# A change to a kernel

A Trainium2 kernel in raw Bass. Each change is traced through the code before it is run; then its result is given, and at the end why.

## The inputs

From the reference program:

~~~python
D_MODEL = 1024
BATCH = 1
SEQ = 512
DEPTH = 1
N_META = 16
HEAD_DIM = 64
N_Q_HEADS = D_MODEL // HEAD_DIM
N_KV_HEADS = N_Q_HEADS // 4
Q_PER_KV = N_Q_HEADS // N_KV_HEADS
WINDOW = 128
BLOCK = 128
ATTN_WIDTH = N_Q_HEADS * HEAD_DIM
KV_WIDTH = N_KV_HEADS * HEAD_DIM
SSM_GROUP = 16
SSM_WIDTH = D_MODEL // 2
SSM_GROUPS = SSM_WIDTH // SSM_GROUP
SSM_STATE = 64
D_FF = ((8 * D_MODEL // 3 + 255) // 256) * 256
NORM_EPS = 1e-6
NEG_INF = -1e30
SPLITS = [ATTN_WIDTH, ATTN_WIDTH + KV_WIDTH, ATTN_WIDTH + 2 * KV_WIDTH,
          ATTN_WIDTH + 2 * KV_WIDTH + SSM_WIDTH,
          ATTN_WIDTH + 2 * KV_WIDTH + SSM_WIDTH + D_MODEL]
IN_WIDTH = SPLITS[-1] + D_MODEL
DEPTH_2 = 2
CHUNK = 64
Q_BLOCK = 128
PLE_DIM = 256
MLA_HEADS = 16
MLA_Q_LORA = D_MODEL // 2
MLA_KV_LORA = D_MODEL // 4
MLA_NOPE = 128
MLA_ROPE = 64
MLA_V = 128
ROPE_THETA = 10000.0
GLA_HEADS = 4
GLA_QK = D_MODEL // 2
GLA_VD = D_MODEL
GLA_DK = GLA_QK // GLA_HEADS
GLA_DV = GLA_VD // GLA_HEADS
def setup_inputs(seed=0):
    out = dict(first_inputs(seed))
    for name, value in second_inputs(seed + 1).items():
        if name != "x":
            out[name + "_2"] = value
    return out
def setup_inputs(seed=0):
    import zlib
    import numpy as np
    out = dict(_drawn_inputs(seed))
    spreads = {}
    factors = {'ffn1_norm': 7.078,
     'mix_norm': 8.0,
     'attn_sinks': 8.0,
     'ssm_a_re': 64.0,
     'ssm_a_im': 3.994,
     'ssm_log_step': 4.087,
     'ssm_b_re': 5.618,
     'ssm_b_im': 5.635,
     'ssm_c_re': 5.594,
     'ssm_c_im': 5.57,
     'ffn2_norm': 8.0,
     'final_norm': 3.138,
     'mla_q_norm_2': 8.0,
     'mla_kv_norm_2': 8.0,
     'mla_w_uq_2': 3.306,
     'mla_w_uk_2': 3.645,
     'gla_b_a_2': 6.144,
     'gla_o_norm_2': 40.145,
     'ln1_g_2': 4.588,
     'ln1_b_2': 4.424,
     'ln2_g_2': 4.331,
     'ln2_b_2': 4.477,
     'ffn_conv_b_2': 8.0,
     'ple_b_gate_2': 64.0}
    for name, (base, spread) in spreads.items():
        noise = np.random.default_rng([zlib.crc32(name.encode()), seed]).standard_normal(out[name].shape)
        drawn = base * np.exp(spread * noise) if base else spread * noise
        out[name] = __import__('jax').numpy.asarray(drawn.astype(out[name].dtype))
    for name, factor in factors.items():
        out[name] = (out[name] * factor).astype(out[name].dtype)
    return out
~~~

## The kernel

This version passes the check below. Parts that the changes do not touch are left out, as marked.

~~~python
from contextlib import ExitStack
import concourse.bass as bass
from concourse import mybir
F32 = mybir.dt.float32
F32R = mybir.dt.float32r
I32 = mybir.dt.int32
ALU = mybir.AluOpType
ACT = mybir.ActivationFunctionType
AX = mybir.AxisListType.X
MUL, ADD, SUB = ALU.mult, ALU.add, ALU.subtract
BASE = 16640
TOP = 229344
# ... lines 13 to 18 left out
H1 = [(0, 264), (264, 264)]
# ... lines 20 to 25 left out
ALPHA = 4 ** 0.25
# ... lines 27 to 43 left out
    def up(self, *keys):
        self.n += self.step
        for k in keys:
            self.at[k] = self.n
        return self.sem, self.step
    def wait_ge(self, e, key):
        if e is COUNTING:
            return
        value = self.n if key is NOW else self.at[key]
        if value > self.seen:
            self.seen = value
            e.wait_ge(self.sem, value)
# ... lines 56 to 78 left out
class Banks:
    def __init__(self, n):
        self.of, self.freed = {}, {}
# ... lines 82 to 85 left out
    def limit(self, n, i=0):
        self.n, self.i = n, i
    def take(self, e, key, b=None):
        if b is None:
            while self.i in self.kept:
                self.i = (self.i + 1) % self.n
            b = self.i
            self.i = (self.i + 1) % self.n
        old = self.holds[b]
        if old is not None and e is not COUNTING:
            self.freed[old].wait_ge(e, ("bank", old))
        self.holds[b] = key
        self.of[key] = b
        return b
    def free(self, tally, key, *keys):
        held = key if isinstance(key, list) else [key]
        for k in held:
            self.freed[k] = tally
        return tally.up(*(("bank", k) for k in held), *keys)
# ... lines 105 to 121 left out
def weight_plan(A):
# ... lines 123 to 128 left out
        for g0, g1 in GROUPS:
# ... lines 130 to 155 left out
    ffn("f1", A["ffn2_w1"][0], "f3", A["ffn2_w3"][0], "f2", A["ffn2_w2"][0], 0)
# ... lines 157 to 171 left out
        up = A["ffn_w_up_2"][i]
# ... lines 173 to 185 left out
    while i < len(plan):
        group = {"f1": 2, "c1": 2, "gs": 3}.get(plan[i][0], 1)
# ... lines 188 to 190 left out
    for n, c in order:
        name, _, kc, _, cuts = plan[n]
# ... lines 193 to 207 left out
def program(nc, A, out):
    with ExitStack() as ctx:
        tallies = []
        def tally(name, step=1):
            tallies.append(Tally(ctx.enter_context(nc.semaphore(name)), step))
            return tallies[-1]
        def landing(name):
            return tally(name, 16)
        s_mm = tally("s_mm")
        s_whi, s_hi, s_fn, s_cp = (tally(n) for n in ("s_whi", "s_hi", "s_fn", "s_cp"))
# ... lines 218 to 224 stand in the diff
        d_mm = [landing(f"d_mm{i}") for i in range(3)]
        d_up, d_ub = ([landing(f"{n}{i}") for i in range(4)] for n in ("d_up", "d_ub"))
        d_yq, d_yl = ([landing(f"{n}{i}") for i in range(4)] for n in ("d_yq", "d_yl"))
        d_snk, d_pr, d_pc, d_inv = (landing(n) for n in ("d_snk", "d_pr", "d_pc", "d_inv"))
        d_prow, d_wa, d_wa2 = landing("d_prow"), landing("d_wa"), landing("d_wa2")
        d_out = [landing(f"d_out{i}") for i in range(3)]
        m = Sbuf(nc, BASE)
        raw = [m(f"raw{i}", [128, RAWCAP]) for i in range(NRAW)]
        uh, ul = m("uh", [128, RING], F32R), m("ul", [128, RING], F32R)
        ident = m("ident", [128, 128])
        ones = m("ones", [128, 128])
        cv = m("cv", [128, 512])
        misc = m("misc", [128, 16])
# ... lines 238 to 243 left out
        psum = ctx.enter_context(nc.psum_tensor("ps", [128, 8, 512], F32))
        bk = Banks(8)
        m1 = Sbuf(nc, PH)
        H = m1("H", [128, 8, T1])
        XH = m1("XH", [128, 8, T1], F32R)
        XL = m1("XL", [128, 8, T1], F32R)
# ... lines 250 to 259 left out
        end_f = m2.at
        m3 = Sbuf(nc, R1)
        xin = m3("xin", [128, 4, 1024])
        mid = R1 + NH * 4 * T1
        m5 = Sbuf(nc, R1 + 8 * 4 * T1)
        crow = m5("crow", [128, 2, 4, 128])
        arow = m5("arow", [32, 2, 2, 64])
        aT = m5("aT", [128, 2, 32])
        assert m5.at <= mid
# ... lines 269 to 274 stand in the diff
        sA1, sA2 = m5("sA1", [128, 32, 16]), m5("sA2", [128, 32, 16])
        assert m5.at <= end_f
        mbg = Sbuf(nc, end_f)
        bgA, bgB = mbg("bgA", [128, 576]), mbg("bgB", [128, 576])
        bgC = mbg("bgC", [128, 528])
        assert mbg.at <= PAR
        st = Sbuf(nc, mbg.at - 2112)("st", [128, 16, 32])
        mst = Sbuf(nc, mbg.at - 2112 - 2304)
        st2, sti = mst("st2", [128, 8, 32]), mst("sti", [128, 32], I32)
# ... lines 284 to 320 left out
        invr, cqv = misc[:, 5:6], misc[:, 8:12]
# ... lines 322 to 371 left out
        scr_y = nc.dram_tensor("scr_y", (4, 128, 8, 66), F32, kind="Internal").ap()
        EPS6, EPS5, SGN, NSGN = (misc[:, i:i + 1] for i in (0, 1, 2, 4))
        one = ones[:, 0:1]
        vbase = {}
        vparts = [[] for _ in range(4)]
        def rows(name, ap, tile, r0, n):
            vbase[name] = 128 * tile + r0
            vparts[tile].append((r0, n, ap))
            return r0 + n
# ... lines 381 to 388 stand in the diff
        r0 = 0
        for name, n in (("mla_q_norm", 4), ("mla_kv_norm", 2), ("gla_b_a", 4), ("gla_o_norm", 8)):
            r0 = rows(name, r8(A[name + "_2"][0]), 1, r0, n)
        r0 = rows("ssm_d", r8(A["ssm_d"][0]), 1, r0, 4)
        r0 = rows("cb", A["ffn_conv_b_2"].rearrange("l (c p) -> (l c) p", p=128), 1, r0, 88)
        cw = A["ffn_conv_w_2"].rearrange("l w (c p) -> l (w c) p", p=128)
# ... lines 395 to 402 stand in the diff
            return col(f"cw{l}", r) if r < 128 else col(f"ct{l}", r - 128)
        hb, xg = cv[:, vbase["ple_b_gate"]:vbase["ple_b_gate"] + 16], cv[:, 112:120]
        plan, units = weight_plan(A)
        final_unit = {x.load: i for i, x in enumerate(units)}
        done = {"sp": 0, "act": 0, "dve": 0, "pe": 0, "act use": 0, "dve use": 0}
        def load_of(name, nth=0):
            runs = [i for i in range(len(plan)) if plan[i][0] == name and (i == 0 or plan[i - 1][0] != name)]
            return runs[nth]
        def loads(e, upto):
            for n in range(done["sp"], min(upto, len(plan))):
                _, src, kc, cols, _ = plan[n]
                i = n % NRAW
                if n >= NRAW:
                    s_wlo.wait_ge(e, ("unit", final_unit[n - NRAW]))
                e.dma_start(raw[i][:, 0:kc * cols].rearrange("p (c n) -> p c n", c=kc), src).then_inc(*d_raw[i].up(n))
                done["sp"] = n + 1
        def halves_of(u):
            x = units[u]
            name, _, kc, cols, _ = plan[x.load]
            v = raw[x.load % NRAW][:, 0:kc * cols].rearrange("p (c n) -> p c n", c=kc)
            src = v[:, x.k0:x.k0 + x.kc, x.c0:x.c0 + x.cols]
            w = x.cols * (2 if x.rep == 2 else 1)
            hi, lo = (t[:, x.at:x.at + x.kc * w].rearrange("p (c n) -> p c n", c=x.kc) for t in (uh, ul))
            if x.rep == 1:
                parts = [(src, hi, lo)]
            elif x.rep == "heads":
                sv = src.rearrange("p c (h n) -> p c h n", h=2)
                parts = [(sv[:, :, :, n0:n1], hi[:, :, d0:d1].rearrange("p c (h n) -> p c h n", h=2),
                          lo[:, :, d0:d1].rearrange("p c (h n) -> p c h n", h=2))
                         for n0, n1, d0, d1 in ((0, 128, 0, 256), (128, 192, 256, 384))]
            else:
                parts = [(src, hi[:, :, r * x.cols:(r + 1) * x.cols], lo[:, :, r * x.cols:(r + 1) * x.cols])
                         for r in range(2)]
            return hi, lo, parts
        def feed_hi(e, name, ahead=1):
            u = done["act use"]
            assert units[u].name == name, (units[u].name, name)
            done["act use"] += 1
            ahead_hi(e, ahead)
        def ahead_hi(e, n):
            for u in range(done["act"], min(done["act use"] + n, len(units))):
                x = units[u]
                d_raw[x.load % NRAW].wait_ge(e, x.load)
                if x.over is not None:
                    s_mm.wait_ge(e, ("unit", x.over))
                for j, (src, h, _) in enumerate(halves_of(u)[2]):
                    e.copy(h, src).then_inc(*s_whi.up((u, j)))
                done["act"] = u + 1
        def feed_lo(e, name, ahead=1):
            u = done["dve use"]
            assert units[u].name == name, (units[u].name, name)
            done["dve use"] += 1
            ahead_lo(e, ahead)
        def ahead_lo(e, n):
            for u in range(done["dve"], min(done["dve use"] + n, len(units))):
                for j, (src, h, l) in enumerate(halves_of(u)[2]):
                    s_whi.wait_ge(e, (u, j))
                    e.tensor_tensor(l, src, h.bitcast(F32), SUB).then_inc(*s_wlo.up(("unit", u)))
                done["dve"] = u + 1
        def next_unit(e, name):
            u = done["pe"]
            assert units[u].name == name, (units[u].name, name)
            done["pe"] += 1
            s_wlo.wait_ge(e, ("unit", u))
            return u
        def mm3(e, o, wh, wl, xh, xl, first, last):
            e.matmul(o, wh, xh, start=first, stop=False)
            e.matmul(o, wh, xl, start=False, stop=False)
            return e.matmul(o, wl, xh, start=False, stop=last)
        def lin(e, name, X, halves, key, xs=None, cols=None, u=None, frees=True):
            if u is None:
                u = next_unit(e, name)
            hi, lo, _ = halves_of(u)
# ... lines 476 to 478 left out
            for hf, (t0, n) in enumerate(halves):
                b = bk.take(e, key + (hf,))
                for k in range(kc):
                    x = k if xs is None else xs[k]
                    s_lo.wait_ge(e, (tag, x))
                    i = mm3(e, psum[0:w1 - w0, b, 0:n], hi[:, k, w0:w1], lo[:, k, w0:w1], xh[:, x, t0:t0 + n],
                            xl[:, x, t0:t0 + n], k == 0, k == kc - 1)
                ends = [("unit", u)] if frees and hf == len(halves) - 1 else []
                i.then_inc(*s_mm.up(key + (hf,), *ends))
            return u
        def lin_piece(e, name, X, t0, n, key, bank, k0, k1):
# ... lines 490 to 494 left out
            hi, lo, _ = halves_of(u)
            for k in range(k0, k1):
                s_lo.wait_ge(e, (tag, k))
                i = mm3(e, psum[:, bk.of[key], 0:n], hi[:, k, :], lo[:, k, :], xh[:, k, t0:t0 + n],
                        xl[:, k, t0:t0 + n], k == 0, k == 7)
            if k1 == 8:
                i.then_inc(*s_mm.up(key, ("unit", u)))
        piece_of = {}
        def lin_pair(e, names, X, halves, keys):
# ... lines 504 to 509 left out
            for k in range(kc):
                s_lo.wait_ge(e, (tag, k))
                for u, key in zip(us, keys):
                    hi, lo, _ = halves_of(u)
                    for hf, (t0, n) in enumerate(halves):
                        i = mm3(e, psum[:, bk.of[key + (hf,)], 0:n], hi[:, k, :], lo[:, k, :], xh[:, k, t0:t0 + n],
                                xl[:, k, t0:t0 + n], k == 0, k == kc - 1)
                        if k == kc - 1:
                            ends = [("unit", u)] if hf == len(halves) - 1 else []
                            i.then_inc(*s_mm.up(key + (hf,), *ends))
        def lin_end(e, name, X, halves, xs, keys, between):
            us, (xh, xl, tag) = [], X
            for hf, (t0, n) in enumerate(halves):
                for j, key in enumerate(keys):
                    if hf == 0:
                        us.append(next_unit(e, name))
                    hi, lo, _ = halves_of(us[j])
                    b = bk.take(e, key + (hf,))
                    kc = units[us[j]].kc
                    for k in range(kc):
# ... lines 530 to 533 left out
                        if k == kc - 1:
                            i.then_inc(*s_mm.up(key + (hf,), *([("unit", us[j])] if hf else [])))
                        if hf:
                            between(j, k)
        def lin_start(e, names, X, halves, keys, between, more=()):
# ... lines 539 to 542 left out
            def chunk(u, key, hf, k):
                t0, n = halves[hf]
                hi, lo, _ = halves_of(u)
                i = mm3(e, psum[:, bk.of[key + (0,)], t0:t0 + n], hi[:, k, :], lo[:, k, :], xh[:, k, t0:t0 + n],
                        xl[:, k, t0:t0 + n], k == 0, k == 7)
                if hf and k == 7:
                    i.then_inc(*s_mm.up(key + (0,), ("unit", u)))
            for name, key in zip(names, keys):
                start(name, key)
            for k in range(9):
                if k < 8:
                    s_lo.wait_ge(e, (tag, k, 0))
# ... lines 555 to 562 left out
            for k in range(4):
                s_lo.wait_ge(e, (tag, k, 1))
                for u, key in us:
                    chunk(u, key, 1, k)
            s_lo.wait_ge(e, (tag, 7, 1))
# ... lines 568 to 570 left out
        def low(e, key):
            (s_pool if key in POOL_LOW else s_lo).wait_ge(e, key)
        POOL_LOW = [("xg", k) for k in range(6)]
        def lin_parts(e, name, X, keys, first, along, behind):
            us, (xh, xl, tag) = [], X
            for part in (range(first), range(first, 8)):
                for j, key in enumerate(keys):
# ... lines 578 to 580 left out
                    hi, lo, _ = halves_of(us[j])
# ... lines 582 to 587 left out
                    if part.start:
                        i.then_inc(*s_mm.up(key + (0,), ("unit", us[j])))
                        behind(j)
        def lin_late(e, name, X, halves, xs, keys, late, between=None):
            us, xh, xl, tag = [], *X
            kc = len(xs)
            for part in (range(0, kc - late), range(kc - late, kc)):
                if part.start and between:
                    between()
                for j, key in enumerate(keys):
# ... lines 598 to 601 left out
                    hi, lo, _ = halves_of(us[j])
                    for hf, (t0, n) in enumerate(halves):
                        for k in part:
                            s_lo.wait_ge(e, (tag, xs[k]))
                            i = mm3(e, psum[:, bk.of[key + (hf,)], 0:n], hi[:, k, :], lo[:, k, :],
                                    xh[:, xs[k], t0:t0 + n], xl[:, xs[k], t0:t0 + n], k == 0, k == kc - 1)
                        if part.start:
                            ends = [("unit", us[j])] if hf == len(halves) - 1 else []
                            i.then_inc(*s_mm.up(key + (hf,), *ends))
        def lin_tok(e, names, X, tiles, ncols, key):
            xh, xl, tag = X
            k0 = 0
            for ui, name in enumerate(names):
                u = next_unit(e, name)
                hi, lo, _ = halves_of(u)
                kc, over = units[u].kc, ui == len(names) - 1
                for ti, t0 in enumerate(tiles):
                    b = bk.take(e, key + (ti,)) if ui == 0 else bk.of[key + (ti,)]
                    for k in range(kc):
                        x = k0 + k
                        s_lo.wait_ge(e, (tag, x))
                        i = mm3(e, psum[:, b, 0:ncols], xh[:, x, t0:t0 + 128], xl[:, x, t0:t0 + 128], hi[:, k, 0:ncols],
                                lo[:, k, 0:ncols], ui == 0 and k == 0, over and k == kc - 1)
                    ends = [("unit", u)] if ti == len(tiles) - 1 else []
                    if over or ends:
                        i.then_inc(*s_mm.up(*([key + (ti,)] if over else []), *ends))
                k0 += kc
        def P(key, n=512, parts=slice(0, 128)):
            return psum[parts, bk.of[key], 0:n]
        def some(halves, hfs):
            return [(hf, span) for hf, span in enumerate(halves) if hfs is None or hf in hfs]
        def colsum(e, tag, parts, halves, hfs=None, bank=None):
            s_cst.wait_ge(e, "ones")
            for hf, (t0, n) in some(halves, hfs):
                b = bk.take(e, (tag, "ss", hf), bank)
                for j, (tile, what, key) in enumerate(parts):
                    what.wait_ge(e, key + (hf,))
                    i = e.matmul(psum[:, b, 0:n], ones[:, :], tile[:, t0:t0 + n], start=j == 0, stop=j == len(parts) - 1)
                i.then_inc(*s_mm.up((tag, "ss", hf)))
        def root(e, tag, halves, scale, eps, r=rbuf, hfs=None):
            s_cst.wait_ge(e, "misc")
            for hf, (t0, n) in some(halves, hfs):
                s_mm.wait_ge(e, (tag, "ss", hf))
                e.activation(r[:, t0:t0 + n], P((tag, "ss", hf), n), ACT.Sqrt, bias=eps,
                             scale=scale).then_inc(*bk.free(s_fn, (tag, "ss", hf), (tag, "rt", hf)))
        def inverse(e, tag, halves, r=rbuf, hfs=None):
# ... lines 648 to 654 left out
        def add_square(e, tag, k, span, hfs=(0,)):
            t0, n = span
            s_cst.wait_ge(e, "misc")
# ... lines 658 to 662 left out
        def scaled(tag, X, C, T, src, gname, t0=0):
            def dve_piece(e, k):
                tp = tmps[(t0 + k) % NTMP][:, 0:T]
                if k >= NTMP:
                    s_lo.wait_ge(e, (tag, k - NTMP))
                e.scalar_tensor_tensor(tp, src[:, k, 0:T], col(gname, k), rbuf[:, 0:T], MUL, MUL).then_inc(
# ... lines 669 to 671 left out
                e.tensor_tensor(X[1][:, k, 0:T], tp, X[0][:, k, 0:T].bitcast(F32), SUB).then_inc(*s_lo.up((tag, k)))
            def act(e):
                for k in range(C):
                    s_dv.wait_ge(e, (tag, "y", k))
                    e.copy(X[0][:, k, 0:T], tmps[(t0 + k) % NTMP][:, 0:T]).then_inc(*s_hi.up((tag, k)))
# ... lines 677 to 681 left out
        def gained_act(e, tag, X, k, src, gname):
            e.activation(X[0][:, k, 0:src.shape[-1]], src, ACT.Identity, scale=col(gname, k)).then_inc(
                *s_hi.up((tag, k)))
        def gained_dve(e, tag, X, k, src, gname):
            n = src.shape[-1]
            s_hi.wait_ge(e, (tag, k))
            e.scalar_tensor_tensor(X[1][:, k, 0:n], src, col(gname, k), X[0][:, k, 0:n].bitcast(F32), MUL, SUB).then_inc(
                *s_lo.up((tag, k)))
# ... lines 690 to 693 left out
            colsum(e, tag, [(accs[0], s_pool, (tag, "acc", 6)), (tmps[6], s_fn, (tag, "sq", 7))], halves)
        def rms_act(e, tag, halves, r):
            root(e, tag, halves, 1.0 / 1024, EPS6, r)
        def scale_dve(e, key, dst, r, *done):
            s_mm.wait_ge(e, key)
            e.tensor_tensor(dst, P(key, dst.shape[-1]), r, MUL).then_inc(*bk.free(s_dv, key, *done))
        X1, MIX = (XH, XL, "ffn1"), (XH, XL, "mix")
        def setup_sp(e):
            x = A["x"][0]
            for half in range(2):
                cs = slice(512 * half, 512 * half + 512)
                for i in range(4):
# ... lines 706 to 711 stand in the diff
                    e.dma_start(vrows[r:r + n, tile, :], ap).then_inc(*d_vr[tile].up("rows"))
            loads(e, 3)
            for j in range(2):
                e.dma_start(arow[:, 0, j, :], A["ssm_a_re"][0]).then_inc(*d_ar.up("a"))
                e.dma_start(arow[:, 1, j, :], A["ssm_a_im"][0]).then_inc(*d_ar.up("a"))
            ls = A["ssm_log_step"]
            e.dma_start(st[:, 0, :], bass.AP(tensor=ls.tensor, offset=ls.offset, ap=[[0, 128], [1, 32]])).then_inc(
                *d_ls.up("step"))
            br, bi = (A[n][0].rearrange("g n c -> n g c") for n in ("ssm_b_re", "ssm_b_im"))
            e.dma_start(sB1[0:64, :, :], br).then_inc(*d_sb.up("b"))
# ... lines 722 to 730 left out
        def setup_pool(e):
            e.memset(ident[:, :], 0.0).then_inc(*s_cst.up("zero"))
            s_cst.wait_ge(e, "zero")
            e.affine_select(out=ident[:, :], in_=ident[:, :], compare_op=ALU.not_equal, fill=1.0, base=0,
                            pattern=[[-1, 128]], channel_multiplier=1).then_inc(*s_cst.up("ident"))
            e.memset(ones[:, :], 1.0).then_inc(*s_cst.up("ones"))
            for j, (p0, p1, c, v) in enumerate(((0, 128, 0, 1e-6), (0, 128, 1, 1e-5), (0, 64, 2, 1.0), (64, 128, 2, -1.0),
                                                (0, 64, 4, -1.0), (64, 128, 4, 1.0))):
                if j:
                    s_cst.wait_ge(e, NOW)
                e.memset(misc[p0:p1, c:c + 1], v).then_inc(*s_cst.up("misc"))
            rms_pool(e, "ffn1", (0, T1))
        def columns_pe(e, tile):
            b = bk.take(e, ("cv", tile))
            d_vr[tile].wait_ge(e, "rows")
            e.transpose(psum[:, b, 0:nv[tile]], vrows[0:nv[tile], tile, :],
                        ident[0:nv[tile], 0:nv[tile]]).then_inc(*s_mm.up(("cv", tile)))
        def columns_dve(e, tile):
# ... lines 749 to 801 stand in the diff
                    if norm and c == 0:
                        norm()
                    if c > 1 or norm:
                        lin(e, n3, X, halves, (st, "b", c))
                    param.step()
                    side.step()
                    param.step()
                    side.step()
                xs = [c % NH for c in range(g0, g1)]
                hid = (HH, HL, (st, "hid", grp))
                lin_late(e, n2, hid, halves, xs, [(st, "d", grp, mm) for mm in range(late)], 4)
                side.step()
                side.step()
                for mm in range(late, ends if grp else 8):
                    lin(e, n2, hid, halves, (st, "d", grp, mm), xs=xs)
                    if grp and mm == 3 and shift:
                        shift()
                    side.step()
            side.drain()
        def ffn_act(e, st, names, halves, gate, down, side, param, ends, before=None, norm=None, fed=0, late=2, shift=False):
            n1, n3, n2 = names
            pipe = Steps()
            for grp, (g0, g1) in enumerate(GROUPS):
                for c in range(g0, g1):
                    if before:
                        before(c)
                    if c > 2 or norm and c >= fed:
                        feed_hi(e, n1)
                    param.step()
                    side.step()
                    if c > 1 or norm:
                        feed_hi(e, n3)
                    param.step()
                    pipe.step()
                    side.step()
                    if norm and c == 0:
                        norm()
                    pipe.add(gate(e, st, grp, c))
                    param.step()
                    side.step()
                feed_hi(e, n2, late - 1)
                pipe.drain()
                for _ in range(1, late):
                    feed_hi(e, n2)
                for mm in range(ends if grp else 8):
                    if mm >= late:
                        feed_hi(e, n2)
                    if grp and mm == 2 and shift:
                        ahead_hi(e, 3)
                    down(e, st, grp, mm)
                    side.step()
        def ffn_dve(e, st, names, halves, gate, down, side, param, ends, before=None, norm=None, fed=0, late=2, shift=False):
            n1, n3, n2 = names
            pipe = Steps()
            for grp, (g0, g1) in enumerate(GROUPS):
                for c in range(g0, g1):
                    if before:
                        before(c)
                    if c > 2 or norm and c >= fed:
                        feed_lo(e, n1)
                    param.step()
                    side.step()
                    if c > 1 or norm:
                        feed_lo(e, n3)
                    param.step()
                    pipe.step()
                    side.step()
                    if norm and c == 0:
                        norm()
# ... lines 871 to 889 left out
        def silu_act(T, war):
            def gate(e, st, grp, c):
                a, t = (x[:, 0:T] for x in silu_tiles(c))
                s_dv.wait_ge(e, (st, "scaled", c))
                if c > 2:
                    s_lo.wait_ge(e, ((st, "hid", int(c - 3 >= NH)), (c - 3) % NH))
                e.activation(t, a, ACT.Tanh, scale=0.5).then_inc(*s_fn.up((st, "tanh", c)))
# ... lines 897 to 903 left out
        def silu_dve(T, halves, norm, war):
            def gate(e, st, grp, c):
# ... lines 906 to 908 left out
                for hf, (t0, n) in enumerate(halves):
                    s_dv.wait_ge(e, (norm, "r", hf))
# ... lines 911 to 967 left out
        def precise_exp(e, o, a, k, r, p):
# ... lines 969 to 973 left out
            cs = [1.0, 0.5, 1 / 6, 1 / 24, 1 / 120, 1 / 720, 1 / 5040]
# ... lines 975 to 994 left out
        def param_pe(e):
            b = bk.take(e, "aT")
            d_ar.wait_ge(e, "a")
            for j in range(2):
                t = e.transpose(psum[:, b, 32 * j:32 * j + 32], arow[:, j, :, :].rearrange("p a n -> p (a n)"),
                                ident[0:32, 0:32])
            t.then_inc(*s_mm.up("aT"))
            yield
            d_cr.wait_ge(e, "c")
            for s in range(2):
                b = bk.take(e, ("sA", s))
                for q in range(4):
                    t = e.transpose(psum[:, b, 128 * q:128 * q + 128], crow[:, s, q, :], ident[:, :])
                t.then_inc(*s_mm.up(("sA", s)))
# ... lines 1009 to 1014 left out
        def param_dve(e):
# ... lines 1016 to 1080 left out
            s_cst.wait_ge(e, "misc")
# ... lines 1082 to 1161 left out
        def s5_pe(e):
            yield
            for hq in range(8):
                yield
                yield
                b = bk.take(e, ("s5t", hq))
                s_pool.wait_ge(e, ("s5", hq, 0))
                for g in range(4):
                    t = e.transpose(psum[:, b, 128 * g:128 * g + 128], bgA[:, 128 * g:128 * g + 128], ident[:, :])
                t.then_inc(*s_mm.up(("s5t", hq)))
                yield
                yield
                b = bk.take(e, ("s5k", hq))
                s_pool.wait_ge(e, ("s5", hq, 1))
                for g in range(4):
                    t = e.matmul(psum[0:16, b, 128 * g:128 * g + 128], sP1[:, 4 * hq + g, :],
                                 bgA[:, 144 * g:144 * g + 128], start=True, stop=True)
                t.then_inc(*s_mm.up(("s5k", hq)))
                yield
                yield
# ... lines 1182 to 1200 left out
        def starts(param, side, make_param, make_side):
            def before(c):
                if c == 7:
                    param.drain()
                    side.add(make_side())
                elif 0 < c < 7:
                    if c == 1:
                        param.add(make_param())
                    param.step()
            return before
        F1 = ("f1", "f3", "f2")
        def first_pe(e):
# ... lines 1213 to 1221 stand in the diff
                    starts(param, side, lambda: param_act(e), lambda: s5_act(e)), lambda: rms_act(e, "ffn1", H1, rbuf), 1)
            side.drain()
# ... lines 1224 to 1232 stand in the diff
        def first_pool(e):
            for _ in s5_pool(e):
                pass
            rms_pool(e, "mix", (0, T1))
        def hidden_over(e):
            s_mm.wait_ge(e, ("F1", "d", 1, 7, 1))
        def ssm_sp(e):
            first_u = load_of("u")
            loads(e, first_u + 3)
# ... lines 1242 to 1245 left out
            for hq in range(8):
# ... lines 1247 to 1251 left out
                if hq == 4:
                    loads(e, first_u + 4)
                if hq == 6:
                    loads(e, first_u + 5)
        kio, kkv = tmps[3][:, 0:66], tmps[3][:, 66:330].rearrange("p (g k) -> p g k", g=4)
        rmix, vmix = mbuf[:, 16:528], misc[:, 5:10]
        def ssm_pool(e):
            hidden_over(e)
            s_mm.wait_ge(e, ("mix", "ss", 1))
# ... lines 1261 to 1314 left out
        def u_dve(e, q):
            for hf, (t0, n) in enumerate(H1):
                s_dv.wait_ge(e, ("mix", "r", hf))
# ... lines 1318 to 1392 left out
        def ssm_act(e):
# ... lines 1394 to 1404 left out
            for hq in range(8):
                if hq in (0, 2):
                    feed_hi(e, "k")
                if hq == 4:
# ... lines 1409 to 1411 left out
                    for i in (1, 3):
                        s_mm.wait_ge(e, ("v", i))
                        e.activation(V[:, i, :], P(("v", i), 256), ACT.Identity, scale=vmix[:, i:i + 1]).then_inc(
# ... lines 1415 to 1474 left out
        def y_dve(e, q):
# ... lines 1476 to 1480 left out
            e.scalar_tensor_tensor(uv, uv, col("ssm_d", q), yv3, MUL, ADD).then_inc(*s_dv.up(("Yd", q)))
# ... lines 1482 to 1491 left out
        def y_act(e, q):
# ... lines 1493 to 1500 left out
            e.activation(a, a, ACT.Tanh, scale=0.7978845608028654).then_inc(*s_fn.up(("Yth", q)))
# ... lines 1502 to 1522 left out
        def scores_pe(e, i):
            g, n = i // 4, i % 4
            keys = spans(n)
# ... lines 1526 to 1614 left out
        def values_pe(e, i):
            g, n = i // 4, i % 4
            keys = spans(n)
# ... lines 1618 to 1647 left out
        def ga_act(e, name, c):
            if name == "ga":
                s_dv.wait_ge(e, ("ga in", c))
                e.activation(Mg[:, c, :], Mg[:, c, :], ACT.Tanh, scale=0.5).then_inc(*s_fn.up(("ga", c)))
# ... lines 1652 to 1755 left out
        def merge_act(e):
# ... lines 1757 to 1760 left out
            for c in range(8):
                g1, g2 = tmps[2 * c % 6][:, 0:512], tmps[(2 * c + 1) % 6][:, 0:512]
# ... lines 1763 to 1766 left out
                e.activation(g1, g1, ACT.Tanh, scale=0.5).then_inc(*s_fn.up())
                s_mm.wait_ge(e, ("sb", c, 0))
                e.activation(g2, P(("sb", c, 0)), ACT.Tanh, scale=0.5).then_inc(
                    *bk.free(s_fn, ("sb", c, 0), ("gates", c)))
                s_dv.wait_ge(e, ("merged", c))
                e.copy(MH[:, c, :], g1).then_inc(*s_hi.up(("M", c)))
# ... lines 1773 to 1777 left out
        def merge_dve(e):
            for q in range(4):
                s_hi.wait_ge(e, ("Y", q))
                e.tensor_tensor(YL[:, q, :], U[:, q, 16:528], YH[:, q, :].bitcast(F32), SUB).then_inc(*s_lo.up(("Y", q)))
            for c in range(8):
                g1, g2 = tmps[2 * c % 6][:, 0:512], tmps[(2 * c + 1) % 6][:, 0:512]
                for name in ("gs", "sa", "sb"):
                    if c or name != "gs":
                        feed_lo(e, name)
                    if c and name == "gs":
                        if c > 2:
                            s_lo.wait_ge(e, ("M", c - 3))
# ... lines 1790 to 1794 left out
                e.scalar_tensor_tensor(g1, g1, 1.0, g2, ADD, MUL).then_inc(*s_dv.up())
                s_dv.wait_ge(e, NOW)
                e.scalar_tensor_tensor(g1, Mg[:, c, :], 2.0, g1, MUL, ADD).then_inc(*s_dv.up(("merged", c)))
                s_hi.wait_ge(e, ("M", c))
                e.tensor_tensor(ML[:, c, :], g1, MH[:, c, :].bitcast(F32), SUB).then_inc(*s_lo.up(("M", c)))
# ... lines 1800 to 1813 left out
        def positions_sp(e):
# ... lines 1815 to 1820 left out
            s_cst.wait_ge(e, "misc")
            e.dma_start(invr, A["inv_freq"]).then_inc(*d_inv.up("f"))
        def positions_pe(e):
# ... lines 1824 to 1827 left out
            e.transpose(psum[:, b, 0:4], prf4, ident[0:4, 0:4]).then_inc(*s_mm.up("cq"))
# ... lines 1829 to 1874 left out
        def second_pe(e):
            param, side = Steps(), Steps()
            side.add(positions_pe(e))
            ffn_pe(e, "F2", F1, X2, H2, side, param, 8, norm=lambda: rms_pe(e, "ffn2", H2))
        def second_act(e):
            param, side = Steps(), Steps()
            side.add(positions_act(e))
            ffn_act(e, "F2", F1, H2, silu_act(T2, second_war), down_act(16, T2, "x0", X0, "final"), side, param, 8,
                    norm=lambda: rms_act(e, "ffn2", H2, rbuf))
            side.drain()
        def second_dve(e):
            param, side = Steps(), Steps()
            side.add(positions_dve(e))
            ffn_dve(e, "F2", F1, H2, silu_dve(T2, H2, "ffn2", second_war), down_dve(H2, 16, T2, "x0", X0, "final"), side,
                    param, 8, norm=lambda: inverse(e, "ffn2", H2, rbuf))
# ... lines 1890 to 1897 left out
        def kr_over(e):
            s_lo.wait_ge(e, ("xk", 1))
            s_dv.wait_ge(e, ("xk", "y", 1))
            s_dv.wait_ge(e, ("rope", "kr", 0))
        def cq_over(e):
            s_mm.wait_ge(e, ("cq", 3, 0))
            s_lo.wait_ge(e, ("xq", 3))
# ... lines 1905 to 1963 left out
        def query_norm_act(e):
            s_mm.wait_ge(e, "qss")
            e.activation(rq, P("qss", 4), ACT.Sqrt, bias=EPS5, scale=1.0 / 512).then_inc(*bk.free(s_fn, "qss", "qrt"))
        def latent_first_dve(e):
# ... lines 1968 to 1991 left out
            e.tensor_tensor(KRL[:, :], KR, KRH[:, :].bitcast(F32), SUB).then_inc(*s_lo.up("KR"))
# ... lines 1993 to 1997 left out
        def latent_first_pool(e):
            s_dv.wait_ge(e, ("x0", "r", 0))
            for k in range(8):
                s_lo.wait_ge(e, ("x0", k))
# ... lines 2002 to 2030 left out
        def queries_dve(e, p):
# ... lines 2032 to 2034 left out
            else:
                cq_over(e)
                s_lo.wait_ge(e, "KR")
# ... lines 2038 to 2062 left out
        def latent_scores_pe(e, h):
            p, hh = h // 2, h % 2
            s_lo.wait_ge(e, "KR")
            s_lo.wait_ge(e, ("qr", p))
# ... lines 2067 to 2170 left out
        def latent_project_dve(e, half):
            for c in range(5 if half else 8):
                if half == 0 or c:
                    feed_lo(e, "mo", 2 if half and c == 2 else 1)
                s_mm.wait_ge(e, ("mproj", half, c, 0))
# ... lines 2176 to 2179 left out
                e.scalar_tensor_tensor(HV[:, c, :], HV[:, c, :], 1.0 if half else xg[:, c:c + 1], P(("mproj", half, c, 0)),
                                       MUL, ADD).then_inc(*bk.free(s_dv, ("mproj", half, c, 0), ("mh", half, c),
# ... lines 2182 to 2270 left out
        def layer_pool(e, tag, xt):
# ... lines 2272 to 2282 left out
            s_mm.wait_ge(e, (xt, "shift"))
# ... lines 2284 to 2291 left out
            def late(k, hf):
# ... lines 2293 to 2308 left out
        def layer_shift_pe(e, xt):
            b = bk.take(e, (xt, "shift"))
            s_pool.wait_ge(e, (xt, "two"))
            e.matmul(psum[:, b, :], ones[:, :], accs[1][:, 0:512], start=True, stop=True).then_inc(
# ... lines 2313 to 2321 left out
        def layer_shift_dve(e, tag, xt, before):
            s_mm.wait_ge(e, (xt, "shift"))
            p = P((xt, "shift"))
            for k in (3, 0, 1, 2, 4, 5, 6, 7):
# ... lines 2326 to 2331 left out
                d.then_inc(*(bk.free(s_dv, (xt, "shift"), (xt, "c", k)) if k == 7 else s_dv.up((xt, "c", k))))
# ... lines 2333 to 2365 left out
        def layer_root_act(e, xt, hf):
            s_dv.wait_ge(e, (xt, "var", hf))
            s_cst.wait_ge(e, "misc")
            e.activation(part(rbuf, hf), part(VAR, hf), ACT.Sqrt, bias=EPS5).then_inc(*s_fn.up((xt, "rt", hf)))
        def layer_ready_act(e):
            s_cst.wait_ge(e, "misc")
            e.activation(misc[:, 3:4], one, ACT.Sqrt, bias=EPS5).then_inc(*s_fn.up())
        def layer_high_act(e, xt, i, which, hf, ks):
            for k in ks:
                s_dv.wait_ge(e, (xt, "g", k, hf))
                e.activation(part(XH2[:, k, :], hf), in_h(k, hf), ACT.Identity,
                             bias=col(f"ln{which}_b", 8 * i + k)).then_inc(*s_hi.up((xt, k, hf)))
        def layer_bias_act(e, xt, i, which):
            for k in range(8):
                s_lo.wait_ge(e, (xt, k))
                e.activation(HV[:, k, :], HV[:, k, :], ACT.Identity, bias=col(f"ln{which}_b", 8 * i + k)).then_inc(
# ... lines 2382 to 2428 left out
        def conv_gate_act(l):
            def gate(e, st, grp, c):
                yu, yg, a = conv_tiles(c)
                if c > 4:
                    s_lo.wait_ge(e, ((st, "hid", int(c - 5 >= NH)), (c - 5) % NH))
                if c > 2:
                    s_dv.wait_ge(e, (st, "in", c - 3))
                for y, ab, cc in ((yu, "a", c), (yg, "b", c + 22)):
                    s_mm.wait_ge(e, (st, ab, c, 0))
                    e.activation(y, P((st, ab, c, 0)), ACT.Identity, bias=col("cb", 44 * l + cc),
                                 scale=tap(l, 2, cc)).then_inc(*s_fn.up((st, "tap", ab, c)))
# ... lines 2440 to 2446 left out
                e.activation(a, a, ACT.Tanh, scale=0.7978845608028654).then_inc(*s_fn.up((st, "gth", c)))
# ... lines 2448 to 2481 left out
        def conv_down_dve(l):
            def down(e, st, grp, mm):
# ... lines 2484 to 2491 left out
                else:
                    s_cp.wait_ge(e, (f"x1{l}", "b", mm))
                    e.scalar_tensor_tensor(h, h, 2.0 * ALPHA, p, MUL, ADD).then_inc(*bk.free(s_dv, (st, "d", grp, mm, 0)))
# ... lines 2495 to 2541 left out
        def tail_pe(e, l):
# ... lines 2543 to 2546 left out
            ffn_pe(e, st, CONV, (XH2, XL2, f"x1{l}"), H2, side, none, 5, shift=lambda: layer_shift_pe(e, x2),
                   late=3)
# ... lines 2549 to 2581 left out
        def tail_act(e, l):
# ... lines 2583 to 2619 left out
            s_dv.wait_ge(e, "hb")
            for c in range(8):
# ... lines 2622 to 2627 left out
                e.activation(gate_tile(c), P(("pg", l, c, 0)), ACT.Tanh, scale=0.5,
                             bias=hb[:, 8 * l + c:8 * l + c + 1]).then_inc(*bk.free(s_fn, ("pg", l, c, 0), ("pg", l, c)))
# ... lines 2630 to 2685 left out
        def gla_sp(e):
            s_lo.wait_ge(e, ("x20", 7))
# ... lines 2688 to 2698 left out
        def gate_dve(e, c):
            z, y = GL[:, c, :], KT[:, c, :]
            s_mm.wait_ge(e, ("gz", c))
            e.tensor_scalar(z, P(("gz", c)), col("gla_b_a", c), None, ADD).then_inc(*bk.free(s_dv, ("gz", c)))
# ... lines 2703 to 2737 left out
        def gate_unit_act(e, c):
# ... lines 2739 to 2742 left out
            e.activation(a, P(("gr", c, 0)), ACT.Tanh, scale=0.5).then_inc(*s_fn.up(("gr", c)))
# ... lines 2744 to 2763 left out
                e.tensor_copy(cur[:, :], p).then_inc(*bk.free(s_dv, ("up", h, n), ("st", h, n)))
# ... lines 2765 to 2808 left out
        def head_high_act(e, h):
            s_mm.wait_ge(e, ("gr", 7, 0))
            for v, o in enumerate(head_tiles(h)):
                s_dv.wait_ge(e, ("hg", h, v))
                e.copy(XH2[:, 2 * h + v, :], o).then_inc(*s_hi.up(("xg", 2 * h + v)))
# ... lines 2814 to 2820 left out
        def head_gate_dve(e, h):
            s_dv.wait_ge(e, (("hs", h), "r", 0))
            for v, o in enumerate(head_tiles(h)):
                c = 2 * h + v
                e.scalar_tensor_tensor(o, o, col("gla_o_norm", c), root_tile(h)[:, 0:512], MUL, MUL).then_inc(*s_dv.up())
# ... lines 2826 to 2828 left out
        def head_low(e, h, what):
            for v, o in enumerate(head_tiles(h)):
                c = 2 * h + v
                s_hi.wait_ge(e, ("xg", c))
                e.tensor_tensor(XL2[:, c, :], o, XH2[:, c, :].bitcast(F32), SUB).then_inc(*what.up(("xg", c)))
# ... lines 2834 to 2885 left out
        def gla_act(e):
# ... lines 2887 to 2889 left out
            for c in range(4):
                feed_hi(e, "gq", 3 if c == 3 else 1)
                s_mm.wait_ge(e, ("gq", c, 0))
                e.activation(GQ[:, c, :], P(("gq", c, 0)), ACT.Copy, scale=128 ** -0.5).then_inc(
# ... lines 2894 to 2897 left out
            for c in range(4):
                s_fn.wait_ge(e, ("ge", c))
                e.activation(KT[:, c, :], KT[:, c, :], ACT.Ln, bias=one).then_inc(*s_fn.up(("gl", c)))
# ... lines 2901 to 3025 left out
        def gla_pool(e):
# ... lines 3027 to 3031 left out
            for k in range(8):
                s_lo.wait_ge(e, ("x3", k))
                s_pool.wait_ge(e, NOW)
                e.tensor_scalar(HV[:, k, :], HV[:, k, :], ALPHA, None, MUL).then_inc(*s_pool.up(("alpha", k)))
# ... lines 3036 to 3108 left out
        with nc.Block() as engines:
            @engines.tensor
            def _(e):
# ... lines 3112 to 3114 left out
            def _(e):
# ... lines 3116 to 3118 left out
            def _(e):
# ... lines 3120 to 3122 left out
            def _(e):
# ... lines 3124 to 3126 left out
            def _(e):
# ... lines 3128 to 3154 left out
~~~

## The check

Each version is built for the chip and then run in the instruction-level simulator with its race detector on. The run must end, and the outputs must be finite and agree with the reference within bounds. A version can fail by a data race, a semaphore race, a deadlock, NaN or inf, wrong values, a read of memory that it has not written, or a refusal by the build. The simulator fills memory that was never written with NaN and refuses most reads of bytes that still belong to an earlier tile.

## Change 1, to the kernel above

~~~diff
--- before.py
+++ after.py
@@ -218,7 +218,7 @@
         s_wlo, s_lo, s_par, s_dv = (tally(n) for n in ("s_wlo", "s_lo", "s_par", "s_dv"))
         s_cst, s_pool = tally("s_cst"), tally("s_pool")
         d_raw = [landing(f"d_raw{i}") for i in range(NRAW)]
-        d_x, d_xme = [landing(f"d_x{i}") for i in range(4)], landing("d_xme")
+        d_x, d_xme, d_g1 = [landing(f"d_x{i}") for i in range(4)], landing("d_xme"), landing("d_g1")
         d_vr = [landing(f"d_vr{i}") for i in range(4)]
         d_ar, d_ls, d_sb, d_cr = (landing(n) for n in ("d_ar", "d_ls", "d_sb", "d_cr"))
         d_kz, d_m0, d_m1, d_m2, d_k, d_b = (landing(n) for n in ("d_kz", "d_m0", "d_m1", "d_m2", "d_k", "d_b"))
@@ -269,6 +269,7 @@
         m3.at = mid
         xme = m3("xme", [16, 1024])
         vrows = m3("vrows", [128, 4, 128])
+        g1row, g1 = m3("g1row", [8, 128]), m3("g1", [128, 8])
         m5.at = mid + 7 * 4 * T1
         assert m3.at <= m5.at
         sB1, sB2 = m5("sB1", [128, 32, 16]), m5("sB2", [128, 32, 16])
@@ -381,8 +382,7 @@
         def r8(ap):
             return ap.rearrange("(c p) -> c p", p=128)
         r0 = 0
-        for name, ap in (("ffn1", A["ffn1_norm"][0]), ("mix", A["mix_norm"][0]), ("ffn2", A["ffn2_norm"][0]),
-                         ("final", A["final_norm"])):
+        for name, ap in (("mix", A["mix_norm"][0]), ("ffn2", A["ffn2_norm"][0]), ("final", A["final_norm"])):
             r0 = rows(name, r8(ap), 0, r0, 8)
         for name in ("ln1_g", "ln1_b", "ln2_g", "ln2_b", "ple_b_gate"):
             r0 = rows(name, A[name + "_2"].rearrange("l (c p) -> (l c) p", p=128), 0, r0, 16)
@@ -395,8 +395,10 @@
         for l in range(2):
             rows(f"cw{l}", cw[l, 0:128, :], 2 + l, 0, 128)
             rows(f"ct{l}", cw[l, 128:132, :], 1, r0 + 4 * l, 4)
-        nv = [112, r0 + 8, 128, 128]
+        nv = [104, r0 + 8, 128, 128]
         def col(name, i=0):
+            if name == "ffn1":
+                return g1[:, i:i + 1]
             return cv[:, vbase[name] + i:vbase[name] + i + 1]
         def tap(l, w, c):
             r = w * 44 + c
@@ -706,6 +708,7 @@
                     e.dma_start(xin[:, i, cs], x[i * 128:(i + 1) * 128, cs]).then_inc(*d_x[i].up(half))
                 if half == 0:
                     e.dma_start(xme[:, :], A["meta_tokens"]).then_inc(*d_xme.up("x"))
+                    loads(e, 1)
             loads(e, 2)
             for tile in range(1, 4):
                 for r, n, ap in vparts[tile]:
@@ -749,53 +752,76 @@
             s_mm.wait_ge(e, ("cv", tile))
             e.tensor_copy(cv[:, 128 * tile:128 * tile + nv[tile]], P(("cv", tile), nv[tile])).then_inc(
                 *bk.free(s_dv, ("cv", tile), ("col", tile)))
+        def turn_input_pe(e, c):
+            b = bk.take(e, ("xt", c))
+            for i in range(4):
+                d_x[i].wait_ge(e, c // 4)
+                t = e.transpose(psum[:, b, i * 128:(i + 1) * 128], xin[:, i, c * 128:(c + 1) * 128], ident[:, :])
+            t.then_inc(*s_mm.up(("xt", c)))
         def setup_pe(e):
             s_cst.wait_ge(e, "ident")
-            columns_pe(e, 0)
+            b = bk.take(e, "g1")
+            d_g1.wait_ge(e, "row")
+            e.transpose(psum[:, b, 0:8], g1row[:, :], ident[0:8, 0:8]).then_inc(*s_mm.up("g1"))
+            for c in range(2):
+                turn_input_pe(e, c)
             b = bk.take(e, "xm")
             d_xme.wait_ge(e, "x")
             for c in range(8):
                 t = e.transpose(psum[:, b, 16 * c:16 * c + 16], xme[:, c * 128:(c + 1) * 128], ident[0:16, 0:16])
             t.then_inc(*s_mm.up("xm"))
-            for c in range(8):
-                b = bk.take(e, ("xt", c))
-                for i in range(4):
-                    d_x[i].wait_ge(e, c // 4)
-                    t = e.transpose(psum[:, b, i * 128:(i + 1) * 128], xin[:, i, c * 128:(c + 1) * 128], ident[:, :])
-                t.then_inc(*s_mm.up(("xt", c)))
+            for c in range(2, 4):
+                turn_input_pe(e, c)
+            u = next_unit(e, "f1")
+            keys = [("F1", "a", 0, hf) for hf in range(2)]
+            for key in keys:
+                bk.take(e, key)
+            hi, lo, _ = halves_of(u)
+            for k in range(8):
+                if k < 4:
+                    turn_input_pe(e, 4 + k)
+                s_lo.wait_ge(e, ("ffn1", k))
+                for (t0, n), key in zip(H1, keys):
+                    i = mm3(e, psum[:, bk.of[key], 0:n], hi[:, k, :], lo[:, k, :], XH[:, k, t0:t0 + n],
+                            XL[:, k, t0:t0 + n], k == 0, k == 7)
+                    if k == 7:
+                        i.then_inc(*s_mm.up(key, *([("unit", u)] if key == keys[1] else [])))
         def setup_act(e):
+            e.dma_start(g1row[:, :], r8(A["ffn1_norm"][0])).then_inc(*d_g1.up("row"))
             for r, n, ap in vparts[0]:
                 e.dma_start(vrows[r:r + n, 0, :], ap).then_inc(*d_vr[0].up("rows"))
-            s_dv.wait_ge(e, ("col", 0))
+            s_cst.wait_ge(e, "ones")
+            e.activation(misc[:, 3:4], one, ACT.Identity, scale=one).then_inc(*s_fn.up())
+            s_dv.wait_ge(e, "g1")
             for c in range(8):
                 if c == 4:
-                    feed_hi(e, "f1")
+                    feed_hi(e, "f1", 0)
                 s_dv.wait_ge(e, ("h0", c))
                 gained_act(e, "ffn1", X1, c, H[:, c, :], "ffn1")
                 square(e, "ffn1", c, H[:, c, :], (0, T1), (0, 1))
+            ahead_hi(e, 1)
         def setup_dve(e):
-            columns_dve(e, 0)
+            s_mm.wait_ge(e, "g1")
+            e.tensor_copy(g1[:, :], P("g1", 8)).then_inc(*bk.free(s_dv, "g1", "g1"))
             s_mm.wait_ge(e, "xm")
             e.tensor_copy(H[:, :, 0:16], P("xm", 128).rearrange("p (c n) -> p c n", n=16)).then_inc(
                 *bk.free(s_dv, "xm", "hm"))
-            s_dv.wait_ge(e, ("col", 0))
-            e.tensor_scalar(hb, hb, 0.5, None, MUL).then_inc(*s_dv.up("hb"))
-            e.tensor_scalar(xg, cv[:, vbase["final"]:vbase["final"] + 8], ALPHA, None, MUL).then_inc(*s_dv.up("xg"))
             for c in range(9):
                 if c < 8:
                     s_mm.wait_ge(e, ("xt", c))
                     e.tensor_copy(H[:, c, 16:528], P(("xt", c))).then_inc(*bk.free(s_dv, ("xt", c), ("h0", c)))
-                if c == 5:
-                    feed_lo(e, "f1")
+                if c == 4:
+                    feed_lo(e, "f1", 0)
                 if c:
                     gained_dve(e, "ffn1", X1, c - 1, H[:, c - 1, :], "ffn1")
-        def ffn_pe(e, st, names, X, halves, side, param, ends, before=None, norm=None, shift=None, late=2):
+            ahead_lo(e, 1)
+        def ffn_pe(e, st, names, X, halves, side, param, ends, before=None, norm=None, fed=0, shift=None, late=2):
             n1, n3, n2 = names
             for grp, (g0, g1) in enumerate(GROUPS):
                 for c in range(g0, g1):
                     if before:
                         before(c)
-                    if c > 2 or norm:
+                    if c > 2 or norm and c >= fed:
                         lin(e, n1, X, halves, (st, "a", c))
                     param.step()
                     side.step()
@@ -1213,9 +1239,9 @@
             param, side = Steps(), Steps()
             def norm():
                 rms_pe(e, "ffn1", H1)
-                for tile in range(1, 4):
+                for tile in range(4):
                     columns_pe(e, tile)
-            ffn_pe(e, "F1", F1, X1, H1, side, param, 8, starts(param, side, lambda: param_pe(e), lambda: s5_pe(e)), norm)
+            ffn_pe(e, "F1", F1, X1, H1, side, param, 8, starts(param, side, lambda: param_pe(e), lambda: s5_pe(e)), norm, 1)
         def first_act(e):
             param, side = Steps(), Steps()
             ffn_act(e, "F1", F1, H1, silu_act(T1, s5_war), down_act(0, T1, "mix", MIX, "mix"), side, param, 8,
@@ -1224,9 +1250,12 @@
         def first_dve(e):
             param, side = Steps(), Steps()
             def norm():
-                for tile in range(1, 4):
+                for tile in range(4):
                     columns_dve(e, tile)
                 inverse(e, "ffn1", H1, rbuf)
+                s_dv.wait_ge(e, ("col", 0))
+                e.tensor_scalar(hb, hb, 0.5, None, MUL).then_inc(*s_dv.up("hb"))
+                e.tensor_scalar(xg, cv[:, vbase["final"]:vbase["final"] + 8], ALPHA, None, MUL).then_inc(*s_dv.up("xg"))
             ffn_dve(e, "F1", F1, H1, silu_dve(T1, H1, "ffn1", s5_war), down_dve(H1, 0, T1, "mix", MIX, "mix"), side, param, 8,
                     starts(param, side, lambda: param_dve(e), lambda: s5_dve(e)), norm, 1)
             side.drain()
~~~

### Trace

1. The hunks in order.
   - Semaphores: `d_g1 = landing("d_g1")` is added.
   - SBUF: `g1row` [8, 128] and `g1` [128, 8] are added in `m3` after `vrows`, under `assert m3.at <= m5.at`.
   - Columns: "ffn1" leaves tile 0, `nv[0]` goes from 112 to 104, and `col("ffn1", i)` reads `g1`.
   - `setup_sp`: `loads(e, 1)` after the meta tokens.
   - `setup_pe`: `g1` transpose, xt 0 to 1, xm, xt 2 to 3, then f1 unit 0 matmuls interleaved with xt 4 to 7.
   - `setup_act`: a DMA of `g1row`, a warm-up activation into `misc[:, 3:4]`, a wait on "g1", `feed_hi(e, "f1", 0)` at c = 4, and `ahead_hi(e, 1)` at the end.
   - `setup_dve`: copies `g1`, moves `feed_lo` to c = 4 with ahead 0, ends with `ahead_lo(e, 1)`, and loses the `hb` and `xg` scaling.
   - `ffn_pe` gains `fed=0`; `first_pe` passes 1 and does four column tiles; `first_dve` takes over tile 0, `hb` and `xg`.

2. Column counts. Tile 0 now has mix 8 + ffn2 8 + final 8 = 24 rows, then five names of 16 = 80, total 104. `nv[0] = 104` agrees. `xg = cv[:, 112:120]` was at the end of the old 112 columns and does not move; the copy of tile 0 now writes columns 0 to 103 and tile 1 starts at 128, so 112 to 119 stays clear. This closes.

3. New buffers. `g1row` costs 512 bytes and `g1` 32 bytes per partition; an assertion guards them, and `mid` has a left-out `NH` in it. The growth is small, so no total is formed. The writer of `g1row` is the ACT DMA with `d_g1.up("row")`, and PE does `d_g1.wait_ge(e, "row")` before the transpose. `g1` is written by DVE with s_dv key "g1", and ACT does `s_dv.wait_ge(e, "g1")` before using `col("ffn1", c)`. DVE reads `g1` in `gained_dve` only after `s_hi.wait_ge(e, (tag, k))`, an event ACT raises after its own wait on "g1". This closes.

4. Does the local name `g1` in `ffn_pe`, `ffn_dve` or `merge_act` disturb `col`? Each binds `g1` inside its own function, while `col` closes over the name in `program`. The printed lines give no second binding at program level. This closes on what is printed.

5. The warm-up activation reads `one`, a view of `ones`, after `s_cst.wait_ge(e, "ones")`, and writes `misc[:, 3:4]`. The pool memsets touch columns 0, 1, 2 and 4 only, so column 3 has no other setup writer in print. This closes.

6. PE banks in `setup_pe`, taken in rotation from 0 if nothing is kept: g1 in 0, xt0 in 1, xt1 in 2, xm in 3, xt2 in 4, xt3 in 5, the two F1 "a" halves in 6 and 7, xt4 in 0, xt5 in 1, xt6 in 2, xt7 in 3. The waits of the last four are for DVE frees of g1, xt0, xt1 and xm, all of which DVE performs before its c = 4 turn. The two accumulating halves sit in separate banks, so each `start` clears only its own bank. No bank conflict here.

7. s_mm values from PE in issue order: g1 = 1, xt0 = 2, xt1 = 3, xm = 4, xt2 = 5, xt3 = 6. The next PE line is `u = next_unit(e, "f1")`, which contains `s_wlo.wait_ge(e, ("unit", u))` with u = 0. Only after it comes the loop with `if k < 4: turn_input_pe(e, 4 + k)`, whose first trip would raise s_mm to 7 for xt4.

8. Who raises s_wlo for unit 0, and when? The printed source is `ahead_lo`, on DVE: `e.tensor_tensor(l, src, h.bitcast(F32), SUB).then_inc(*s_wlo.up(("unit", u)))`. In `setup_dve` it is reached through `if c == 4: feed_lo(e, "f1", 0)`. The ahead value 0 with `done["dve use"] = 1` gives `range(0, 1)`, so unit 0 is handled exactly at c = 4.

9. DVE by hand.
   - Before the loop: waits s_mm 1, copies `g1`; waits s_mm 4, copies xm.
   - c = 0: waits 2, copies H chunk 0.
   - c = 1: waits 3, copies, then `gained_dve` for chunk 0 after ACT's high part.
   - c = 2 and c = 3: wait 5 and 6, both reached by PE without any s_wlo wait; chunks 1 and 2 get their low parts.
   - c = 4: the body begins `if c < 8: s_mm.wait_ge(e, ("xt", c))`, which needs 7. The `if c == 4:` line with `feed_lo` stands after that wait and after the copy.

10. Can DVE pass the wait for 7? PE's increment to 7 is the last xt4 transpose, which follows the wait for unit 0 in PE's own stream. PE's unit 0 increment is the DVE subtraction, which follows the wait for 7 in DVE's own stream. Each engine runs its own instruction stream and meets others only through semaphores, as the Trainium skill's architecture page states, so neither wait can be skipped.

11. Could the emission of either wait be suppressed? `Tally.wait_ge` emits when `value > self.seen`. For s_wlo on PE this is its first printed wait and unit 0 has a value of at least 1, because `up` adds one before recording. For s_mm on DVE the last seen value is 6 and the new one is 7. Both are emitted. The counting pass supplies the values at build, so the circular order does not stop construction.

12. Could ACT break the cycle? At c = 4 it does `feed_hi(e, "f1", 0)` before waiting for h0 4, so it writes `uh` for unit 0 and raises s_whi, then stops at `s_dv.wait_ge(e, ("h0", 4))`, which DVE raises only after xt4. ACT raises neither s_mm nor s_wlo in these lines. It joins the standstill.

13. Remaining places. The `fed` parameter is positional only in `first_pe`, where the tenth argument lands on `fed`; `second_pe` and `tail_pe` use keywords. With fed = 1 PE skips unit 0 at c = 0, as ACT and DVE already do. The `hb` and `xg` operations wait on `("col", 0)` after the tile 0 copy. The keys `("F1", "a", 0, hf)` match those `lin` would raise. These close.

14. Finding: PE waits for weight unit 0 before transposing xt4, and DVE waits for xt4 before producing weight unit 0. The cycle holds on every schedule and is met during setup, before any output. The forecast is a run that stops with PE, DVE and ACT all waiting.

Verdict before the run: it deadlocks (chance of passing: 3 in 100).

### Result

The version failed with a semaphore race.

~~~text
SemaphoreRace: SP (I-24785) increments semaphore 114:d_x0 from 16 to 32 and is not ordered after PE (I-198)'s wait for it >= 16, which can be met by SP (I-24779) (incremented it to 16) and also by this update: on hardware the wait may pass after either.
~~~

## Trying a fix

PE's I-198 waits for `d_x0` at 16, key half 0. SP's I-24779 brings it to 16; I-24785 is half 1, bringing it to 32. SP waits for neither PE nor the first landing, so that count can mix halves. The change likely exposed this: xt 0 now precedes the meta tokens. One semaphore per half, waited at its full 64, cures it.

Steps 7 to 11's deadlock remains: `feed_lo` must precede DVE's xt4 wait. In `norm`, after banks 4 and 5 for sums, `columns_pe` reaches 6 and 7, held by F1 "a"; DVE frees those only after the columns. Banks 0 to 3 are free there; restarting rotation at 1 restores the former sequence.

~~~diff
--- before.py
+++ after.py
@@ -219,5 +219,5 @@
         s_cst, s_pool = tally("s_cst"), tally("s_pool")
         d_raw = [landing(f"d_raw{i}") for i in range(NRAW)]
-        d_x, d_xme, d_g1 = [landing(f"d_x{i}") for i in range(4)], landing("d_xme"), landing("d_g1")
+        d_x, d_xme, d_g1 = [landing(f"d_x{i}") for i in range(2)], landing("d_xme"), landing("d_g1")
         d_vr = [landing(f"d_vr{i}") for i in range(4)]
         d_ar, d_ls, d_sb, d_cr = (landing(n) for n in ("d_ar", "d_ls", "d_sb", "d_cr"))
@@ -706,5 +706,5 @@
                 cs = slice(512 * half, 512 * half + 512)
                 for i in range(4):
-                    e.dma_start(xin[:, i, cs], x[i * 128:(i + 1) * 128, cs]).then_inc(*d_x[i].up(half))
+                    e.dma_start(xin[:, i, cs], x[i * 128:(i + 1) * 128, cs]).then_inc(*d_x[half].up("x"))
                 if half == 0:
                     e.dma_start(xme[:, :], A["meta_tokens"]).then_inc(*d_xme.up("x"))
@@ -745,5 +745,5 @@
             rms_pool(e, "ffn1", (0, T1))
         def columns_pe(e, tile):
-            b = bk.take(e, ("cv", tile))
+            b = bk.take(e, ("cv", tile), tile)
             d_vr[tile].wait_ge(e, "rows")
             e.transpose(psum[:, b, 0:nv[tile]], vrows[0:nv[tile], tile, :],
@@ -755,6 +755,6 @@
         def turn_input_pe(e, c):
             b = bk.take(e, ("xt", c))
+            d_x[c // 4].wait_ge(e, "x")
             for i in range(4):
-                d_x[i].wait_ge(e, c // 4)
                 t = e.transpose(psum[:, b, i * 128:(i + 1) * 128], xin[:, i, c * 128:(c + 1) * 128], ident[:, :])
             t.then_inc(*s_mm.up(("xt", c)))
@@ -808,9 +808,9 @@
                 *bk.free(s_dv, "xm", "hm"))
             for c in range(9):
+                if c == 4:
+                    feed_lo(e, "f1", 0)
                 if c < 8:
                     s_mm.wait_ge(e, ("xt", c))
                     e.tensor_copy(H[:, c, 16:528], P(("xt", c))).then_inc(*bk.free(s_dv, ("xt", c), ("h0", c)))
-                if c == 4:
-                    feed_lo(e, "f1", 0)
                 if c:
                     gained_dve(e, "ffn1", X1, c - 1, H[:, c - 1, :], "ffn1")
@@ -1242,4 +1242,5 @@
                 for tile in range(4):
                     columns_pe(e, tile)
+                bk.limit(bk.n, 1)
             ffn_pe(e, "F1", F1, X1, H1, side, param, 8, starts(param, side, lambda: param_pe(e), lambda: s5_pe(e)), norm, 1)
         def first_act(e):
~~~

Each half's semaphore receives exactly four increments of 16, all counted by PE's wait on it. DVE makes unit 0 from ACT's high part before asking for xt4, so PE can proceed. Column tiles wait only for xt4 to xt7 frees, and F1 "b" then takes banks 1 and 2, with the pointer at 3 as before the change. The risks are left-out uses of `d_x`, hidden bank assumptions, and further faults in the overlaid setup buffers. Chance of passing: 77 in 100.

The patched version passed the check.

The pass confirms the patched version as a whole on the simulator; it was not run on a chip, and no hunk was tested alone. The patch cures the race but gives up an overlap: a half's first transpose now waits for all four row blocks. That DVE frees the F1 "a" banks "only after the columns" rests partly on a guess: the freeing line is left out.

## Why change 1 failed

An increment that a wait did not count is safe if ordered after that wait or after the increments it counted; half 1's was ordered after neither. The passing kernel printed the same waits and increments, but there PE awaited the meta tokens (`d_xme`) first. The Trainium skill's DMA page warns that a second DMA's early completions can fill a shared count, so a chip could transpose stale `xin`.

The trace in hindsight. No step visited `d_x[i].wait_ge(e, c // 4)`. Step 7 counts s_mm through `turn_input_pe` and passes over the wait inside it. Setting that wait beside the two `d_x[i].up(half)` increments, and noting that the wait on `d_xme` had come before it, would have shown the race.

Steps 7 to 11 found a real second fault in the printed order, which the patched version removes. Its stall was not seen in a run, because the race was reported first. Step 14 failed by treating the stall as the first event, although the xt0 wait precedes it on PE.

Step 9 is also wrong in a detail: after waiting for 4 on s_mm, DVE's waits for 2 and 3 are skipped by `if value > self.seen`.

Step 13 closes `first_pe` without carrying step 6's bank rotation into `norm()`. That would have led to the held banks 6 and 7 and to another likely cycle; the line that frees them is left out, and no run showed that stall. Step 13 also miscounts: with `e` counted, the value that lands on `fed` is the eleventh argument of the call, not the tenth.

To carry over. When a change moves a wait on a DMA semaphore earlier, list every DMA that increments that semaphore: a wait for 16 that is not already known to be met is unsafe when a second DMA's increments are ordered neither after that wait nor after the first DMA's increments.
